# A change to a kernel

A Trainium2 kernel in raw Bass. Each change is traced through the code before it is run; then its result is given, and at the end why.

## The inputs

From the reference program:

~~~python
D_MODEL = 1024
BATCH = 1
SEQ = 512
DEPTH = 1
HEAD_DIM = 64
NSA_HEADS = 8
NSA_KV_HEADS = 2
SWA_HEADS = 8
SWA_KV_HEADS = 2
CMP_BLOCK = 32
CMP_STRIDE = 16
CMP_HIDDEN = 256
SLC_BLOCK = 64
N_SELECT = 16
NSA_WINDOW = 512
SWA_WINDOW = 128
Q_BLOCK = 128
RMS_EPS = 1e-6
NEG = -1e30
BIG = 1e30
NSA_WIDTH = NSA_HEADS * HEAD_DIM
SWA_WIDTH = SWA_HEADS * HEAD_DIM
KV_NSA = NSA_KV_HEADS * HEAD_DIM
KV_SWA = SWA_KV_HEADS * HEAD_DIM
SPLIT_SIZES = (NSA_WIDTH, 2 * KV_NSA, 2 * KV_NSA, 2 * KV_NSA, 3 * NSA_HEADS, NSA_WIDTH,
               SWA_WIDTH, 2 * KV_SWA, SWA_WIDTH, 2 * D_MODEL)
D_IN = sum(SPLIT_SIZES)
DEPTH_2 = 2
N_MIXERS = 2
N_A = (DEPTH_2 + 1) // 2
N_B = DEPTH_2 // 2
N_META = 16
EXPAND = 2
E_CONV = EXPAND * D_MODEL
CONV_WIDTH = 3
E_MLSTM = EXPAND * D_MODEL
N_HEADS = 4
DV = E_MLSTM // N_HEADS
DK = DV // 2
QK = N_HEADS * DK
CHUNK = 64
_drawn_inputs = setup_inputs
def setup_inputs(seed=0):
    out = dict(first_inputs(seed))
    for name, value in second_inputs(seed + 1).items():
        if name != "x":
            out[name + "_2"] = value
    return out
def setup_inputs(seed=0):
    import zlib
    import numpy as np
    out = dict(_drawn_inputs(seed))
    spreads = {}
    factors = {'b_ada': 2.928, 'pe_cmp_k': 45.209, 'pe_cmp_v': 8.0, 'mlstm_head_norm_w_2': 4.69}
    for name, (base, spread) in spreads.items():
        noise = np.random.default_rng([zlib.crc32(name.encode()), seed]).standard_normal(out[name].shape)
        drawn = base * np.exp(spread * noise) if base else spread * noise
        out[name] = __import__('jax').numpy.asarray(drawn.astype(out[name].dtype))
    for name, factor in factors.items():
        out[name] = (out[name] * factor).astype(out[name].dtype)
    return out
~~~

## The kernel

This version passes the check below. Parts that the changes do not touch are left out, as marked.

~~~python
import numpy as np
import concourse.bass as bass
from concourse import mybir
from concourse.alu_op_type import AluOpType as ALU
from contextlib import ExitStack, contextmanager
F32 = mybir.dt.float32
F32R = mybir.dt.float32r
ACT = mybir.ActivationFunctionType
AX = mybir.AxisListType
P = 128
D = 1024
KD = D // P
T1 = 512
META = 16
T2 = META + T1
EPS = 1e-6
NEG = -1e30
DH = 64
NH = 8
QT = T1 // P
NPAIR = NH // 2
CB, CS = 32, 16
NC = (T1 - CB) // CS + 1
WINDOW = 128
LH = 4
DK, DV = 256, 512
KE = 2 * D // P
CHUNK = 2048
TB1 = [(0, 0, T1)]
TB2 = [(0, 0, META + 256), (1, META + 256, 256)]
STILES = [(0, META)] + [(META + P * j, P) for j in range(T1 // P)]
N_ADA = 8
N_PROJ, N_CMP, N_ATT, N_WO, N_OUT = 8, 4, 16, 4, 4
N_CIN, N_COUT, N_MLSTM = 32, 8, 40
STAGES = dict(proj=N_PROJ, cmp=N_CMP, att=N_ATT, wo=N_WO, out=N_OUT,
              cin=N_CIN, cout=N_COUT, mlstm=N_MLSTM)
START = {}
for _name, _n in STAGES.items():
    START[_name] = sum(v for k, v in list(STAGES.items())[:len(START)])
N_CHUNKS = sum(STAGES.values())
SMALL = [("c", KD), ("b_ada", 24), ("g_pre", KD), ("g_post", KD), ("w_gate", 24 * KD), ("sinks", NH),
# ... lines 42 to 47 left out
    def enter(self, loop):
        self.loop, self.outer, self.n = loop, self.n, 0
# ... lines 50 to 60 left out
    def trips(self, name, count):
        for c in self.counters:
            c.enter(name)
        self.loop = name
        with self.e.bass.Fori(0, count, 1, engines=[self.e.engine]) as i:
            self.i = i
            yield i
        for c in self.counters:
            c.leave(count)
        self.loop, self.i = None, 0
    def done(self, ins, point=None, counter=None):
        c = counter or self.own
        ins.then_inc(c.sem, 1)
        c.n += 1
        if point:
            self.points[point] = (c.name, c.loop, c.n)
        return ins
# ... lines 78 to 85 left out
    def wait(self, point, lag=0):
        if point in self.known["points"]:
            name, loop, local = self.known["points"][point]
            self.e.wait_ge(self.known["sems"][name], self.value(name, loop, local, lag))
        else:
            assert not self.known["points"], point
    def after_own(self):
        if self.known["points"]:
            self.e.wait_ge(self.own.sem, self.value(self.own.name, self.loop, self.own.n))
def build(nc, known, wstream, w_ada, smalls, x_t, meta_t, w_mgate, out_t):
    points, ctx = {}, ExitStack()
    with ctx:
        def sb(name, shape, dt=F32, stack=ctx, side="left"):
            return stack.enter_context(nc.sbuf_tensor(name, [P] + list(shape), dt, side=side))
        def psum(name, shape):
            return ctx.enter_context(nc.psum_tensor(name, [P] + list(shape), F32))
        def sem(name):
            return ctx.enter_context(nc.semaphore(name))
# ... lines 104 to 114 left out
        lin = [psum("lin0", [2, 512]), psum("lin1", [2, 512])]
        aux = [psum(f"aux{i}", [512]) for i in range(4)]
# ... lines 117 to 122 left out
        ident = sb("ident", [P])
        ones = sb("ones", [P])
        tmp = sb("tmp", [2, T2])
        sq = sb("squares", [2, T2])
        ssum = sb("square_sum", [T2])
        rstd = sb("rstd", [T2])
        mask = sb("mask", [P])
# ... lines 130 to 146 left out
        def sb1(name, shape, dt=F32):
            return sb(name, shape, dt, one)
        K_C, V_C, K_S, V_S, K_W, V_W, Q_B, K_B, V_B = 4, 5, 6, 7, 8, 9, 10, 14, 15
# ... lines 150 to 192 left out
        two, conv, ml = ExitStack(), ExitStack(), ExitStack()
# ... lines 194 to 200 left out
        conv.close()
        def sb2(name, shape, dt=F32):
            return sb(name, shape, dt, ml)
        ghi = sb2("mix_hi", [4, T2], F32R)
        glo = sb2("mix_lo", [4, T2], F32R)
        qk = sb2("qk_T", [4, T2])
        v_T = sb2("v_T", [4, T2])
        v_tok = sb2("v_tok", [len(STILES), DV])
        att = sb2("att_T", [len(STILES), T2])
        oz = sb2("oz", [4, T2])
        neg_m = sb2("neg_m", [LH, T2])
        e_m = sb2("e_m", [LH, T2])
        rden = sb2("rden", [T2])
        u_c = sb2("u_c", [len(STILES), LH])
        ucur = sb2("u_head", [len(STILES)])
        hcur = sb2("head_w_cur", [4])
        ml.close()
        rows = sb("gate_rows", [7, T2], stack=two)
        wm = sb("w_mgate_raw", [KD, P], stack=two)
        wm_hi = sb("w_mgate_hi", [KD, P], F32R, two)
        wm_lo = sb("w_mgate_lo", [KD, P], F32R, two)
        sel = sb("select", [LH, P], stack=two)
        two.close()
        loops = {}
        pe_n, ch_n = Counter("pe", s_pe, known), Counter("chunk", s_chunk, known)
        act_n, dve_n = Counter("act", s_act, known), Counter("dve", s_dve, known)
        block = ctx.enter_context(nc.Block())
        @block.sync
        def _(eng):
            eng.dma_start(small_c[:], smalls).then_inc(s_small, 16)
            for c in range(N_ADA):
                eng.dma_start(ada_w[:, c, :], w_ada[c, :, :]).then_inc(s_ada[c], 16)
            for h in range(2):
                eng.dma_start(raw[h][:], wstream[h, :, :]).then_inc(raw_full[h], 16)
            with eng.bass.Fori(0, N_CHUNKS // 2 - 1, 1, engines=[eng.engine]) as i:
                for h in range(2):
                    eng.wait_ge(s_lo, i * 2 + (h + 1))
                    eng.dma_start(raw[h][:], wstream[bass.ds(i * 2 + (h + 2), 1), :, :]
                                  .rearrange("a p n -> (a p) n")).then_inc(raw_full[h], 16)
            eng.wait_ge(s_lo, N_CHUNKS - 1)
            eng.dma_start(raw[0][:], wstream[N_CHUNKS, :, :]).then_inc(raw_full[0], 16)
            eng.wait_ge(s_out, 16 * KD)
        @block.gpsimd
        def _(eng):
            eng.memset(ident[:], 0.0).then_inc(s_const, 1)
            eng.memset(ones[:], 1.0).then_inc(s_const, 1)
            eng.memset(mask[:], 0.0).then_inc(s_const, 1)
            eng.memset(eps[:], EPS).then_inc(s_const, 1)
            for h in range(NH):
                eng.memset(slopes[:, h:h + 1], 2.0 ** -(8.0 * (h + 1) / NH)).then_inc(s_const, 1)
            eng.memset(seen[:], 1.0).then_inc(s_const, 1)
            eng.iota(dist[:], [[1, T1]], base=-(T1 - P), channel_multiplier=-1,
                     allow_small_or_imprecise_dtypes=True).then_inc(s_const, 1)
            eng.iota(dist_c[:], [[-P, QT], [CS, 32]], base=CB - 1, channel_multiplier=-1,
                     allow_small_or_imprecise_dtypes=True).then_inc(s_const, 1)
            eng.wait_ge(s_const, 15)
            eng.affine_select(out=ident[:], in_=ident[:], compare_op=ALU.not_equal, fill=1.0, base=0,
                              pattern=[[-1, P]], channel_multiplier=1).then_inc(s_const, 1)
            eng.affine_select(out=mask[:], in_=mask[:], compare_op=ALU.is_ge, fill=NEG, base=0,
                              pattern=[[1, P]], channel_multiplier=-1).then_inc(s_const, 1)
            eng.affine_select(out=seen[:], in_=seen[:], compare_op=ALU.is_ge, fill=0.0, base=-(CB - 1),
                              pattern=[[0, 1]], channel_multiplier=1).then_inc(s_const, 1)
            eng.affine_select(out=dist[:], in_=dist[:], compare_op=ALU.is_ge, fill=NEG, base=T1 - P,
                              pattern=[[-1, T1]], channel_multiplier=1).then_inc(s_const, 1)
            eng.affine_select(out=dist_c[:], in_=dist_c[:], compare_op=ALU.is_ge, fill=NEG, base=-(CB - 1),
                              pattern=[[P, QT], [-CS, 32]], channel_multiplier=1).then_inc(s_const, 1)
            eng.wait_ge(s_const, 20)
            eng.affine_select(out=dist_w[:], in_=dist[:, T1 - 2 * P:T1], compare_op=ALU.is_gt, fill=NEG,
                              base=0, pattern=[[1, 2 * P]], channel_multiplier=-1).then_inc(s_const, 1)
            with eng.bass.Fori(0, N_CHUNKS // 2, 1, engines=[eng.engine]) as i:
                for h in range(2):
                    eng.wait_ge(s_hi, i * 2 + (h + 1))
                    eng.tensor_tensor(wlo[h][:], raw[h][:], whi[h][:].bitcast(F32), ALU.subtract).then_inc(s_lo, 1)
            eng.wait_ge(s_hi, N_CHUNKS + 1)
            eng.tensor_tensor(wlo[0][:], raw[0][:], whi[0][:].bitcast(F32), ALU.subtract).then_inc(s_lo, 1)
        def chunk_lands_and_splits(a, per, first):
            h = first % 2
            a.e.wait_ge(raw_full[h], a.i * (8 * per) + 16 * (first // 2 + 1) if per else 16 * (first // 2 + 1))
            if per:
                a.e.wait_ge(s_chunk, a.i * per + (N_ADA + first - 1))
            elif first > 1:
                a.e.wait_ge(s_chunk, N_ADA + first - 1)
            a.e.activation(whi[h][:], raw[h][:], ACT.Copy).then_inc(s_hi, 1)
        def all_chunks(a, stage):
            a.e.wait_ge(s_chunk, N_ADA + START[stage] + STAGES[stage])
        def chunk_ready(t, per, first):
            t.e.wait_ge(s_lo, t.i * per + (first + 1) if per else first + 1)
        def group(t, half, col, stride, kts, outs, hi_of, lo_of, point=None, chunk_end=False, ks=None, ready=None):
            ks = range(kts) if ks is None else ks
            n = 3 * ks[0]
            for k in ks:
                if ready:
                    t.wait(f"{ready}{k}")
                c0 = k * stride + col
                for w, x in ((whi, hi_of), (whi, lo_of), (wlo, hi_of)):
                    for o, (_, t0, cnt) in outs:
                        ins = t.e.matmul(o, w[half][:, c0:c0 + P], x(k, t0, cnt), start=(n == 0),
                                         stop=(n == 3 * kts - 1))
                    n += 1
            if n == 3 * kts:
                t.done(ins, point, ch_n if chunk_end else None)
        def lin_outs(slot, tbs):
            return [(lin[slot][:, b, 0:n], (b, t0, n)) for b, t0, n in tbs]
        def x_hi(k, t0, n):
            return xhi[:, k, t0:t0 + n]
        def x_lo(k, t0, n):
            return xlo[:, k, t0:t0 + n]
        def norm_squares_act(a, nm, src, t0, n, tiles, ready=None):
            for k in range(tiles):
                if ready:
                    a.wait(f"{ready}{k}")
                if k >= 2:
                    a.wait(f"{nm}_add{k - 2}")
                a.done(a.e.activation(sq[:, k % 2, 0:n], src(k, t0, n), ACT.Square), f"{nm}_sq{k}")
        def norm_adds_dve(v, nm, n, tiles):
            for k in range(tiles):
                v.wait(f"{nm}_sq{k}")
                if k == 1:
                    v.done(v.e.tensor_tensor(ssum[:, 0:n], sq[:, 0, 0:n], sq[:, 1, 0:n], ALU.add), f"{nm}_add1")
                elif k > 1:
                    v.after_own()
                    v.done(v.e.tensor_tensor(ssum[:, 0:n], ssum[:, 0:n], sq[:, k % 2, 0:n], ALU.add), f"{nm}_add{k}")
                else:
                    points[f"{nm}_add0"] = (v.own.name, v.loop, v.own.n + 1)
        def norm_total_pe(t, nm, tbs, tiles, banks=(2, 3)):
            t.wait(f"{nm}_add{tiles - 1}")
            for (b, t0, n), bank in zip(tbs, banks):
                t.done(t.e.matmul(aux[bank][:, 0:n], ones[:], ssum[:, t0:t0 + n], start=True, stop=True),
                       f"{nm}_tot{b}")
        def norm_root_act(a, nm, tbs, width, banks=(2, 3)):
            for (b, t0, n), bank in zip(tbs, banks):
                a.wait(f"{nm}_tot{b}")
                a.done(a.e.activation(rstd[:, t0:t0 + n], aux[bank][:, 0:n], ACT.Sqrt, bias=eps[:], scale=1.0 / width),
                       f"{nm}_root")
        def norm_invert_dve(v, nm, n):
            v.wait(f"{nm}_root")
            v.done(v.e.reciprocal(rstd[:, 0:n], rstd[:, 0:n]), f"{nm}_rstd")
            v.after_own()
        def norm_apply_dve(v, nm, src, t0, n, weight):
            def low(k):
                v.wait(f"{nm}_hi{k}")
                v.done(v.e.tensor_tensor(xlo[:, k, 0:n], tmp[:, k % 2, 0:n], xhi[:, k, 0:n].bitcast(F32), ALU.subtract),
                       f"{nm}_lo{k}")
            for k in range(KD):
                v.after_own()
                v.done(v.e.scalar_tensor_tensor(tmp[:, k % 2, 0:n], src(k, t0, n), weight(k), rstd[:, 0:n],
                                                ALU.mult, ALU.mult), f"{nm}_n{k}")
                if k >= 1:
                    low(k - 1)
            low(KD - 1)
# ... lines 351 to 354 left out
        def residual(k, t0, n):
            return res[:, k, t0:t0 + n]
        v_banks = [aux[2], aux[3], lin[0][:, 1, :]]
        def att_banks(e):
            return (aux[0], aux[1], aux[2]) if e == 0 else (aux[3], lin[0][:, 1, :], lin[1][:, 1, :])
        def v_of(tile, j, e):
            return proj[:, tile, P * j + e * DH:P * j + (e + 1) * DH]
        SBLOCKS = [(b, max(STILES[j][0], t0), t0 + n - max(STILES[j][0], t0), j)
                   for b, t0, n in TB2 for j in range(len(STILES)) if STILES[j][0] < t0 + n]
        PAIR = [(e * DH, e * DH + DH) for e in range(2)]
        @block.tensor
        def _(eng):
            t = Engine(eng, [pe_n, ch_n], known, points)
# ... lines 368 to 434 left out
            with t.trips("att", NPAIR):
# ... lines 436 to 551 left out
            for b, t0, n in TB2:
                m = 0
                for k in range(KD):
                    for w, x in ((wm_hi, xhi), (wm_hi, xlo), (wm_lo, xhi)):
                        ins = eng.matmul(aux[b][:, 0:n], w[:, k, :], x[:, k, t0:t0 + n], start=(m == 0), stop=(m == 3 * KD - 1))
                        m += 1
            t.done(ins, "mgates")
            t.wait("rows_done")
            t.wait("rows_em")
            for x in range(2):
                for h in range(LH):
                    for b, t0, n in TB2:
                        q = (x * LH + h) * 2 + b
                        if q >= 2:
                            t.wait(f"bc_ev{q - 2}")
                        t.done(eng.matmul(aux[2 + b][:, 0:n], sel[0:LH, h, :], rows[0:LH, 5 + x, t0:t0 + n],
                                          start=True, stop=True), f"bc{q}")
            for j, (s0, ln) in enumerate(STILES):
                ins = eng.transpose(aux[0][0:ln, LH * j:LH * j + LH], rows[0:LH, 4, s0:s0 + ln], ident[0:LH, 0:LH])
            t.done(ins, "u_T")
            t.wait("ml_ready")
            with t.trips("mlstm", LH):
                def projections(chunks):
                    for c in chunks:
                        chunk_ready(t, 10, START["mlstm"] + c)
                        for g in range(2):
                            j = 2 * c + g
                            t.wait(f"ml_ev{j - 2}" if j >= 2 else f"mlo_ev{6 + j}", 0 if j >= 2 else 1)
                            group(t, c % 2, g * P, 256, KD, lin_outs(g, TB2), x_hi, x_lo, f"ml_g{j}", g == 1)
                projections(range(4))
                t.wait("ml_ev7")
                q = 0
                for j, (s0, ln) in enumerate(STILES):
                    if j >= 2:
                        t.wait(f"vtk{j - 2}")
                    else:
                        t.wait("hn_root", 1)
                    for vt in range(4):
                        ins = eng.transpose(aux[2 + j % 2][0:ln, P * vt:P * vt + P], v_T[:, vt, s0:s0 + ln], ident[:])
                    t.done(ins, f"vtr{j}")
                for q, (b, t0, n, j) in enumerate(SBLOCKS):
                    s0, ln = STILES[j]
                    if q >= 2:
                        t.wait(f"st_ev{q - 2}")
                    for k in range(2):
                        ins = eng.matmul(aux[q % 2][0:ln, 0:n], qk[:, 2 + k, s0:s0 + ln], qk[:, k, t0:t0 + n],
                                         start=(k == 0), stop=(k == 1))
                    t.done(ins, f"st{q}")
                projections(range(4, 6))
                t.wait(f"st_ev{len(SBLOCKS) - 1}")
                t.wait(f"vtk{len(STILES) - 1}")
                for x in range(5):
                    for b, t0, n in TB2:
                        q = 2 * x + b
                        if x >= 1:
                            t.wait(f"h_ev{q - 2}")
                        js = [j for j, (s0, _) in enumerate(STILES) if s0 < t0 + n]
                        for j in js:
                            s0, ln = STILES[j]
                            f = max(s0, t0)
                            w = ones[0:ln, :] if x == 0 else v_tok[0:ln, j, P * (x - 1):P * x]
                            ins = eng.matmul(aux[2 + b][:, f - t0:n], w, att[0:ln, j, f:t0 + n],
                                             start=(j == 0), stop=(j == js[-1]))
                        t.done(ins, f"h{q}")
                projections(range(6, 7))
                norm_total_pe(t, "hn", TB2, 4)
                projections(range(7, 8))
                t.wait("g_lo3")
                for c in range(8, 10):
                    chunk_ready(t, 10, START["mlstm"] + c)
                    for g in range(4):
                        j = 4 * (c - 8) + g
                        t.wait(f"mlo_ev{j - 2}" if j >= 2 else f"ml_ev{14 + j}")
                        group(t, c % 2, g * P, 512, 4, lin_outs(g % 2, TB2), lambda k, t0, n: ghi[:, k, t0:t0 + n],
                              lambda k, t0, n: glo[:, k, t0:t0 + n], f"mlo_g{j}", g == 3)
            norm_total_pe(t, "n4", TB1, KD)
            loops.update({(c.name, k): v for c in (pe_n, ch_n) for k, v in c.loops.items()})
        @block.scalar
        def _(eng):
            a = Engine(eng, [act_n], known, points)
            act = eng.activation
            eng.dma_start(res[:, :, META:T2], x_t).then_inc(s_x, 16)
            eng.dma_start(res[:, :, 0:META], meta_t).then_inc(s_x, 16)
# ... lines 635 to 658 left out
            with a.trips("att", NPAIR):
                def exps(s):
                    i, e = divmod(s, 2)
                    keys, w0 = P * (i + 1), 1056 + (P if i == 0 else 0)
                    a.wait(f"max{s}")
                    spans = [(1024, 1024 + NC), (0, keys), (512, 512 + keys), (w0, 1313)]
                    for x, (p0, p1) in enumerate(spans):
                        a.done(act(probs[e][:, p0:p1], probs[e][:, p0:p1], ACT.Exp, bias=nmaxs[:, e, x:x + 1],
                                   accum_out=prob_ss[:, e, x:x + 1]), f"exp{s}")
                for s in range(2 * QT):
# ... lines 669 to 679 left out
                    if c in (0, 1, 2):
                        if g == 1:
                            eng.wait_ge(s_chunk, a.i * 4 + (N_ADA + START["att"] + c + 1))
                        else:
                            a.wait(f"att_g{s}")
# ... lines 685 to 715 left out
            norm_high_act(a, "n2b", T2)
            def slot_full(stage, per, c, g, point):
                if g == 1:
                    eng.wait_ge(s_chunk, a.i * per + (N_ADA + START[stage] + c + 1))
                else:
                    a.wait(point)
# ... lines 722 to 747 left out
            a.wait("rows_f")
            a.done(act(rows[0:LH, 2, :], rows[0:LH, 1, :], ACT.Abs))
            a.after_own()
            a.done(act(rows[0:LH, 2, :], rows[0:LH, 2, :], ACT.Exp, scale=-1.0))
            a.after_own()
            a.done(act(rows[0:LH, 2, :], rows[0:LH, 2, :], ACT.Ln, bias=1.0), "rows_ln")
            a.wait("rows_m")
            a.done(act(rows[0:LH, 6, :], rows[0:LH, 6, :], ACT.Exp, scale=-1.0), "rows_em")
            with a.trips("mlstm", LH):
                def evacs(c):
                    for g in range(2):
                        j = 2 * c + g
                        slot_full("mlstm", 10, c, g, f"ml_g{j}")
                        if j < 4:
                            dst = qk[:, j, :]
                        elif j < 8:
                            dst = v_T[:, j - 4, :]
                        elif j < 12:
                            dst = oz[:, j - 8, :]
                        if j >= 12:
                            a.wait(f"oz{j - 13}" if j > 12 else "g_lo3", 0 if j > 12 else 1)
                            for b, t0, n in TB2:
                                a.done(act(tmp[:, 0, t0:t0 + n], lin[g][:, b, 0:n], ACT.Tanh, scale=0.5), f"z_ml{j - 12}")
                        else:
                            fn = ACT.Tanh if j >= 8 else ACT.Copy
                            for b, t0, n in TB2:
                                a.done(act(dst[:, t0:t0 + n], lin[g][:, b, 0:n], fn, scale=0.5 if j >= 8 else 1.0),
                                       f"ml_ev{j}")
                for c in range(4):
                    chunk_lands_and_splits(a, 10, START["mlstm"] + c + 1)
                    if c == 0:
                        a.wait("g_lo3", 1)
                    evacs(c)
                a.wait("masked")
                for j, (s0, ln) in enumerate(STILES):
                    if s0 + ln < T2:
                        a.done(act(att[0:ln, j, s0 + ln:T2], neg_m[0:ln, bass.ds(a.i, 1), s0 + ln:T2]
                                   .rearrange("p a n -> p (a n)"), ACT.Exp, bias=ucur[0:ln, j:j + 1]))
                    a.done(act(att[0:ln, j, s0:s0 + ln], att[0:ln, j, s0:s0 + ln], ACT.Exp, bias=ucur[0:ln, j:j + 1]),
                           f"decay{j}")
                for c in (4, 5):
                    chunk_lands_and_splits(a, 10, START["mlstm"] + c + 1)
                    evacs(c)
                for b, t0, n in TB2:
                    a.wait(f"h{b}")
                    a.done(act(rden[:, t0:t0 + n], aux[2 + b][:, 0:n], ACT.Abs), f"h_ev{b}")
                chunk_lands_and_splits(a, 10, START["mlstm"] + 7)
                norm_squares_act(a, "hn", lambda k, t0, n: v_T[:, k, t0:t0 + n], 0, T2, 4, "h_done")
                evacs(6)
                chunk_lands_and_splits(a, 10, START["mlstm"] + 8)
                norm_root_act(a, "hn", TB2, DV)
                evacs(7)
                chunk_lands_and_splits(a, 10, START["mlstm"] + 9)
                for k in range(4):
                    a.wait(f"g{k}")
                    a.done(act(ghi[:, k, :], tmp[:, 1, :], ACT.Copy), f"g_hi{k}")
                chunk_lands_and_splits(a, 10, START["mlstm"] + 10)
            a.wait("mlo_ev7")
            norm_squares_act(a, "n4", residual, META, T1, KD)
            norm_root_act(a, "n4", TB1, D)
            for k in range(KD):
                a.wait(f"out_t{k}")
# ... lines 810 to 812 left out
        def _(eng):
            v = Engine(eng, [dve_n], known, points)
            tt, ts, stt, copy = eng.tensor_tensor, eng.tensor_scalar, eng.scalar_tensor_tensor, eng.tensor_copy
            def move(out, src):
                return ts(out, src, 1.0, None, ALU.mult)
            def flat(ap):
                return ap.rearrange("p a n -> p (a n)")
            eng.wait_ge(s_small, 16)
# ... lines 821 to 855 left out
            def tile_full(stage, per, c, last, point):
                if last:
                    eng.wait_ge(s_chunk, v.i * per + (N_ADA + START[stage] + c + 1) if per
                                else N_ADA + START[stage] + c + 1)
                else:
                    v.wait(point)
# ... lines 862 to 883 left out
            for s, tile in enumerate((V_S, V_W, V_B)):
                v.wait(f"vt{s}")
                v.done(copy(proj[:, tile, :], v_banks[s][:, 0:T1]), f"vtok{s}")
            v.wait("gate_th")
# ... lines 888 to 903 left out
            with v.trips("att", NPAIR):
# ... lines 905 to 965 left out
                        tile_full("att", 4, c, g == 1, f"att_g{s}")
# ... lines 967 to 1040 left out
            norm_invert_dve(v, "n3", T2)
            norm_apply_dve(v, "n3b", residual, 0, T2, lambda k: norm_c[:, 1, k:k + 1])
            eng.wait_ge(s_x2, 32)
            v.done(copy(wm_hi[:], wm[:]))
            for h in range(LH):
                v.done(ts(sel[0:LH, h, :], ones[0:LH, :], ident[0:LH, h:h + 1], None, ALU.mult))
            v.after_own()
            v.done(tt(wm_lo[:], wm[:], wm_hi[:].bitcast(F32), ALU.subtract), "wm_split")
            v.done(eng.memset(rows[0:LH, 5, :], 0.0))
            v.done(eng.memset(u_c[:], 0.0))
            row = [rows[0:LH, r, :] for r in range(7)]
            v.wait("mgates")
            for b, t0, n in TB2:
                v.done(ts(rows[0:LH, 0, t0:t0 + n], aux[b][0:LH, 0:n], mb_c[0:LH, :], None, ALU.add))
                v.done(ts(rows[0:LH, 1, t0:t0 + n], aux[b][32:32 + LH, 0:n], mb_c[32:32 + LH, :], None, ALU.add), "rows_f")
            v.after_own()
            v.done(ts(row[3], row[1], 0.0, None, ALU.min))
# ... lines 1058 to 1062 left out
            v.after_own()
            v.done(tt(row[4], row[0], row[1], ALU.subtract))
            v.after_own()
            v.done(eng.tensor_tensor_scan(row[3], row[4], row[5], 0.0, ALU.max, ALU.max))
            v.after_own()
            v.done(tt(row[6], row[1], row[3], ALU.add), "rows_m")
            v.done(ts(row[5], row[3], -1.0, None, ALU.mult), "rows_done")
            for x, dst in enumerate((neg_m, e_m)):
                for h in range(LH):
                    for b, t0, n in TB2:
                        q = (x * LH + h) * 2 + b
                        v.wait(f"bc{q}")
                        v.done(copy(dst[:, h, t0:t0 + n], aux[2 + b][:, 0:n]), f"bc_ev{q}")
            v.wait("u_T")
            for j, (s0, ln) in enumerate(STILES):
                v.done(copy(u_c[0:ln, j, :], aux[0][0:ln, LH * j:LH * j + LH]), "ml_ready")
            v.after_own()
            with v.trips("mlstm", LH):
                hd = bass.ds(v.i, 1)
                v.done(move(ucur[:], u_c[:, :, hd].rearrange("p j a -> p (j a)")))
                v.done(move(hcur[:], head_c[:, bass.ds(v.i * 4, 4)]))
                for j, (s0, ln) in enumerate(STILES):
                    v.done(tt(att[0:ln, j, s0:s0 + ln], flat(neg_m[0:ln, hd, s0:s0 + ln]), mask[0:ln, 0:ln], ALU.add), "masked")
                for j, (s0, ln) in enumerate(STILES):
                    v.wait(f"vtr{j}")
                    v.done(copy(v_tok[0:ln, j, :], aux[2 + j % 2][0:ln, :]), f"vtk{j}")
                v.wait(f"decay{len(STILES) - 1}")
                for q, (b, t0, n, j) in enumerate(SBLOCKS):
                    ln = STILES[j][1]
                    v.wait(f"st{q}")
                    v.after_own()
                    v.done(stt(att[0:ln, j, t0:t0 + n], att[0:ln, j, t0:t0 + n], DK ** -0.5, aux[q % 2][0:ln, 0:n],
                               ALU.mult, ALU.mult), f"st_ev{q}")
                v.wait("h_ev1")
                v.done(tt(rden[:], rden[:], flat(e_m[:, hd, :]), ALU.max))
                v.after_own()
                v.done(eng.reciprocal(rden[:], rden[:]))
                v.after_own()
                for x in range(1, 5):
                    for b, t0, n in TB2:
                        v.wait(f"h{2 * x + b}")
                        v.done(tt(v_T[:, x - 1, t0:t0 + n], aux[2 + b][:, 0:n], rden[:, t0:t0 + n], ALU.mult),
                               f"h_ev{2 * x + b}")
                    points[f"h_done{x - 1}"] = ("dve", "mlstm", v.own.n)
                norm_adds_dve(v, "hn", T2, 4)
                v.after_own()
                def output_gates(k):
                    v.wait(f"z_ml{k}")
                    for b, t0, n in TB2:
                        v.done(stt(sq[:, 1, t0:t0 + n], tmp[:, 0, t0:t0 + n], 1.0, lin[k % 2][:, b, 0:n], ALU.add, ALU.mult),
                               f"ml_ev{12 + k}")
                    v.after_own()
                    v.done(stt(oz[:, k, :], oz[:, k, :], 1.0, sq[:, 1, :], ALU.add, ALU.mult), f"oz{k}")
                    v.after_own()
                output_gates(0)
                output_gates(1)
                norm_invert_dve(v, "hn", T2)
                output_gates(2)
                output_gates(3)
                for k in range(4):
                    v.after_own()
                    v.done(stt(tmp[:, 1, :], v_T[:, k, :], hcur[:, k:k + 1], rstd[:], ALU.mult, ALU.mult))
                    v.after_own()
                    v.done(stt(tmp[:, 1, :], tmp[:, 1, :], 0.25, oz[:, k, :], ALU.mult, ALU.mult), f"g{k}")
                    v.wait(f"g_hi{k}")
                    v.done(tt(glo[:, k, :], tmp[:, 1, :], ghi[:, k, :].bitcast(F32), ALU.subtract), f"g_lo{k}")
                    v.after_own()
                for j in range(KD):
                    c, g = divmod(j, 4)
                    tile_full("mlstm", 10, 8 + c, g == 3, f"mlo_g{j}")
                    for b, t0, n in TB2:
                        v.done(tt(res[:, j, t0:t0 + n], res[:, j, t0:t0 + n], lin[j % 2][:, b, 0:n], ALU.add), f"mlo_ev{j}")
            norm_adds_dve(v, "n4", T1, KD)
            norm_invert_dve(v, "n4", T1)
# ... lines 1137 to 1142 left out
def lay_out(i):
    def chunks(w, cols):
        k, n = w.shape
        return w.reshape(k // P, P, n // cols, cols).transpose(2, 1, 0, 3).reshape(n // cols, P, k // P * cols)
# ... lines 1147 to 1150 left out
    def per_partition(a):
        return np.ascontiguousarray(a.reshape(-1, P).T)
# ... lines 1153 to 1181 left out
    def tiles(w):
        return np.ascontiguousarray(w.reshape(-1, P, w.shape[1]).transpose(1, 0, 2))
    def twice(a):
        return np.concatenate([a, a], 0)
# ... lines 1186 to 1197 left out
def kernel(**inputs):
# ... lines 1199 to 1203 left out
    for _ in range(2):
        nc = _bacc.Bacc("TRN2", target_bir_lowering=False, num_devices=1)
        args = {n: nc.dram_tensor(n, a.shape, _mybir.dt.from_np(a.dtype), kind="ExternalInput").ap()
                for n, a in arrays.items()}
        out = nc.dram_tensor("out_t", (D, T1), _mybir.dt.float32, kind="ExternalOutput").ap()
# ... lines 1209 to 1213 left out
~~~

## The check

Each version is built for the chip and then run in the instruction-level simulator with its race detector on. The run must end, and the outputs must be finite and agree with the reference within bounds. A version can fail by a data race, a semaphore race, a deadlock, NaN or inf, wrong values, a read of memory that it has not written, or a refusal by the build. The simulator fills memory that was never written with NaN and refuses most reads of bytes that still belong to an earlier tile.

## Change 1, to the kernel above

~~~diff
--- before.py
+++ after.py
@@ -208,18 +208,17 @@
         v_tok = sb2("v_tok", [len(STILES), DV])
         att = sb2("att_T", [len(STILES), T2])
         oz = sb2("oz", [4, T2])
-        neg_m = sb2("neg_m", [LH, T2])
-        e_m = sb2("e_m", [LH, T2])
+        neg_m = sb2("neg_m", [T2])
+        e_m = sb2("e_m", [T2])
         rden = sb2("rden", [T2])
-        u_c = sb2("u_c", [len(STILES), LH])
         ucur = sb2("u_head", [len(STILES)])
+        head_row = sb2("head_row", [P])
         hcur = sb2("head_w_cur", [4])
+        rows = sb2("gate_rows", [7, T2])
         ml.close()
-        rows = sb("gate_rows", [7, T2], stack=two)
         wm = sb("w_mgate_raw", [KD, P], stack=two)
         wm_hi = sb("w_mgate_hi", [KD, P], F32R, two)
         wm_lo = sb("w_mgate_lo", [KD, P], F32R, two)
-        sel = sb("select", [LH, P], stack=two)
         two.close()
         loops = {}
         pe_n, ch_n = Counter("pe", s_pe, known), Counter("chunk", s_chunk, known)
@@ -361,6 +360,10 @@
             return proj[:, tile, P * j + e * DH:P * j + (e + 1) * DH]
         SBLOCKS = [(b, max(STILES[j][0], t0), t0 + n - max(STILES[j][0], t0), j)
                    for b, t0, n in TB2 for j in range(len(STILES)) if STILES[j][0] < t0 + n]
+        gbuf = [tmp[:, 1, :], sq[:, 0, :]]
+        U_COL = 300
+        def h_banks(x):
+            return aux[2:4] if x % 2 == 0 else aux[0:2]
         PAIR = [(e * DH, e * DH + DH) for e in range(2)]
         @block.tensor
         def _(eng):
@@ -556,74 +559,78 @@
                         ins = eng.matmul(aux[b][:, 0:n], w[:, k, :], x[:, k, t0:t0 + n], start=(m == 0), stop=(m == 3 * KD - 1))
                         m += 1
             t.done(ins, "mgates")
-            t.wait("rows_done")
-            t.wait("rows_em")
-            for x in range(2):
-                for h in range(LH):
-                    for b, t0, n in TB2:
-                        q = (x * LH + h) * 2 + b
-                        if q >= 2:
-                            t.wait(f"bc_ev{q - 2}")
-                        t.done(eng.matmul(aux[2 + b][:, 0:n], sel[0:LH, h, :], rows[0:LH, 5 + x, t0:t0 + n],
-                                          start=True, stop=True), f"bc{q}")
-            for j, (s0, ln) in enumerate(STILES):
-                ins = eng.transpose(aux[0][0:ln, LH * j:LH * j + LH], rows[0:LH, 4, s0:s0 + ln], ident[0:LH, 0:LH])
-            t.done(ins, "u_T")
-            t.wait("ml_ready")
             with t.trips("mlstm", LH):
-                def projections(chunks):
+                def projections(chunks, after_first=None):
                     for c in chunks:
                         chunk_ready(t, 10, START["mlstm"] + c)
                         for g in range(2):
                             j = 2 * c + g
                             t.wait(f"ml_ev{j - 2}" if j >= 2 else f"mlo_ev{6 + j}", 0 if j >= 2 else 1)
                             group(t, c % 2, g * P, 256, KD, lin_outs(g, TB2), x_hi, x_lo, f"ml_g{j}", g == 1)
-                projections(range(4))
-                t.wait("ml_ev7")
-                q = 0
+                            if g == 0 and after_first:
+                                after_first()
+                projections(range(1))
+                t.wait("rows_done")
+                t.wait("head_row")
+                t.wait("hn_root", 1)
+                for x in range(2):
+                    for b, t0, n in TB2:
+                        eng.matmul(aux[2 * x + b][:, 0:n], head_row[0:LH, :], rows[0:LH, 5 + x, t0:t0 + n],
+                                   start=True, stop=True)
                 for j, (s0, ln) in enumerate(STILES):
-                    if j >= 2:
-                        t.wait(f"vtk{j - 2}")
-                    else:
-                        t.wait("hn_root", 1)
-                    for vt in range(4):
-                        ins = eng.transpose(aux[2 + j % 2][0:ln, P * vt:P * vt + P], v_T[:, vt, s0:s0 + ln], ident[:])
-                    t.done(ins, f"vtr{j}")
+                    ins = eng.matmul(aux[3][0:ln, U_COL + j:U_COL + j + 1], rows[0:LH, 4, s0:s0 + ln],
+                                     head_row[0:LH, 0:1], start=True, stop=True)
+                t.done(ins, "bc")
+                projections(range(1, 3))
+                t.wait("ml_ev3")
+                t.wait("bc_ev_act")
+                t.wait("bc_ev_dve")
                 for q, (b, t0, n, j) in enumerate(SBLOCKS):
                     s0, ln = STILES[j]
-                    if q >= 2:
-                        t.wait(f"st_ev{q - 2}")
+                    if q >= 4:
+                        t.wait(f"st_ev{q - 4}")
                     for k in range(2):
-                        ins = eng.matmul(aux[q % 2][0:ln, 0:n], qk[:, 2 + k, s0:s0 + ln], qk[:, k, t0:t0 + n],
+                        ins = eng.matmul(aux[q % 4][0:ln, 0:n], qk[:, 2 + k, s0:s0 + ln], qk[:, k, t0:t0 + n],
                                          start=(k == 0), stop=(k == 1))
                     t.done(ins, f"st{q}")
-                projections(range(4, 6))
-                t.wait(f"st_ev{len(SBLOCKS) - 1}")
+                projections(range(3, 5))
+                t.wait("ml_ev7")
+                for j, (s0, ln) in enumerate(STILES):
+                    t.wait(f"vtk{j - 4}" if j >= 4 else f"st_ev{len(SBLOCKS) - 1}")
+                    for vt in range(4):
+                        ins = eng.transpose(aux[j % 4][0:ln, P * vt:P * vt + P], v_T[:, vt, s0:s0 + ln], ident[:])
+                    t.done(ins, f"vtr{j}")
+                projections(range(5, 6))
                 t.wait(f"vtk{len(STILES) - 1}")
                 for x in range(5):
                     for b, t0, n in TB2:
                         q = 2 * x + b
-                        if x >= 1:
-                            t.wait(f"h_ev{q - 2}")
+                        if x >= 2:
+                            t.wait(f"h_ev{q - 4}")
                         js = [j for j, (s0, _) in enumerate(STILES) if s0 < t0 + n]
                         for j in js:
                             s0, ln = STILES[j]
                             f = max(s0, t0)
                             w = ones[0:ln, :] if x == 0 else v_tok[0:ln, j, P * (x - 1):P * x]
-                            ins = eng.matmul(aux[2 + b][:, f - t0:n], w, att[0:ln, j, f:t0 + n],
+                            ins = eng.matmul(h_banks(x)[b][:, f - t0:n], w, att[0:ln, j, f:t0 + n],
                                              start=(j == 0), stop=(j == js[-1]))
                         t.done(ins, f"h{q}")
-                projections(range(6, 7))
-                norm_total_pe(t, "hn", TB2, 4)
+                projections(range(6, 7), after_first=lambda: norm_total_pe(t, "hn", TB2, 4))
                 projections(range(7, 8))
-                t.wait("g_lo3")
-                for c in range(8, 10):
-                    chunk_ready(t, 10, START["mlstm"] + c)
-                    for g in range(4):
-                        j = 4 * (c - 8) + g
-                        t.wait(f"mlo_ev{j - 2}" if j >= 2 else f"ml_ev{14 + j}")
-                        group(t, c % 2, g * P, 512, 4, lin_outs(g % 2, TB2), lambda k, t0, n: ghi[:, k, t0:t0 + n],
-                              lambda k, t0, n: glo[:, k, t0:t0 + n], f"mlo_g{j}", g == 3)
+                def out_tile(j, **more):
+                    group(t, (j // 4) % 2, (j % 4) * P, 512, 4, lin_outs(j % 2, TB2), lambda k, t0, n: ghi[:, k, t0:t0 + n],
+                          lambda k, t0, n: glo[:, k, t0:t0 + n], f"mlo_g{j}", j % 4 == 3, **more)
+                chunk_ready(t, 10, START["mlstm"] + 8)
+                for j in range(2):
+                    t.wait(f"ml_ev{14 + j}")
+                    out_tile(j, ks=range(3), ready="g_lo")
+                for j in range(2):
+                    out_tile(j, ks=range(3, 4), ready="g_lo")
+                for j in range(2, KD):
+                    if j == 4:
+                        chunk_ready(t, 10, START["mlstm"] + 9)
+                    t.wait(f"mlo_ev{j - 2}")
+                    out_tile(j)
             norm_total_pe(t, "n4", TB1, KD)
             loops.update({(c.name, k): v for c in (pe_n, ch_n) for k, v in c.loops.items()})
         @block.scalar
@@ -751,56 +758,57 @@
             a.done(act(rows[0:LH, 2, :], rows[0:LH, 2, :], ACT.Exp, scale=-1.0))
             a.after_own()
             a.done(act(rows[0:LH, 2, :], rows[0:LH, 2, :], ACT.Ln, bias=1.0), "rows_ln")
-            a.wait("rows_m")
-            a.done(act(rows[0:LH, 6, :], rows[0:LH, 6, :], ACT.Exp, scale=-1.0), "rows_em")
             with a.trips("mlstm", LH):
                 def evacs(c):
                     for g in range(2):
                         j = 2 * c + g
                         slot_full("mlstm", 10, c, g, f"ml_g{j}")
-                        if j < 4:
-                            dst = qk[:, j, :]
-                        elif j < 8:
-                            dst = v_T[:, j - 4, :]
-                        elif j < 12:
-                            dst = oz[:, j - 8, :]
-                        if j >= 12:
-                            a.wait(f"oz{j - 13}" if j > 12 else "g_lo3", 0 if j > 12 else 1)
-                            for b, t0, n in TB2:
-                                a.done(act(tmp[:, 0, t0:t0 + n], lin[g][:, b, 0:n], ACT.Tanh, scale=0.5), f"z_ml{j - 12}")
-                        else:
-                            fn = ACT.Tanh if j >= 8 else ACT.Copy
-                            for b, t0, n in TB2:
-                                a.done(act(dst[:, t0:t0 + n], lin[g][:, b, 0:n], fn, scale=0.5 if j >= 8 else 1.0),
-                                       f"ml_ev{j}")
-                for c in range(4):
+                        dst = qk[:, j, :] if j < 4 else v_T[:, j - 4, :] if j < 8 else oz[:, j - 8, :]
+                        fn = ACT.Tanh if j >= 8 else ACT.Copy
+                        for b, t0, n in TB2:
+                            a.done(act(dst[:, t0:t0 + n], lin[g][:, b, 0:n], fn, scale=0.5 if j >= 8 else 1.0),
+                                   f"ml_ev{j}")
+                def gate_tanh(k):
+                    slot_full("mlstm", 10, 6 + k // 2, k % 2, f"ml_g{12 + k}")
+                    a.wait(f"ml_ev{11 + k}" if k else "g_lo3", 0 if k else 1)
+                    for b, t0, n in TB2:
+                        a.done(act(tmp[:, 0, t0:t0 + n], lin[k % 2][:, b, 0:n], ACT.Tanh, scale=0.5), f"z_ml{k}")
+                for c in range(8):
                     chunk_lands_and_splits(a, 10, START["mlstm"] + c + 1)
+                    if c == 2:
+                        a.wait("g_lo3", 1)
+                    if c < 6:
+                        evacs(c)
                     if c == 0:
-                        a.wait("g_lo3", 1)
-                    evacs(c)
-                a.wait("masked")
-                for j, (s0, ln) in enumerate(STILES):
-                    if s0 + ln < T2:
-                        a.done(act(att[0:ln, j, s0 + ln:T2], neg_m[0:ln, bass.ds(a.i, 1), s0 + ln:T2]
-                                   .rearrange("p a n -> p (a n)"), ACT.Exp, bias=ucur[0:ln, j:j + 1]))
-                    a.done(act(att[0:ln, j, s0:s0 + ln], att[0:ln, j, s0:s0 + ln], ACT.Exp, bias=ucur[0:ln, j:j + 1]),
-                           f"decay{j}")
-                for c in (4, 5):
-                    chunk_lands_and_splits(a, 10, START["mlstm"] + c + 1)
-                    evacs(c)
-                for b, t0, n in TB2:
-                    a.wait(f"h{b}")
-                    a.done(act(rden[:, t0:t0 + n], aux[2 + b][:, 0:n], ACT.Abs), f"h_ev{b}")
-                chunk_lands_and_splits(a, 10, START["mlstm"] + 7)
-                norm_squares_act(a, "hn", lambda k, t0, n: v_T[:, k, t0:t0 + n], 0, T2, 4, "h_done")
-                evacs(6)
-                chunk_lands_and_splits(a, 10, START["mlstm"] + 8)
-                norm_root_act(a, "hn", TB2, DV)
-                evacs(7)
+                        a.wait("bc")
+                        for b, t0, n in TB2:
+                            a.done(act(e_m[:, t0:t0 + n], aux[2 + b][:, 0:n], ACT.Exp, scale=-1.0), "bc_ev_act")
+                    if c == 1:
+                        a.wait("masked")
+                        for j, (s0, ln) in enumerate(STILES):
+                            if s0 + ln < T2:
+                                a.done(act(att[0:ln, j, s0 + ln:T2], neg_m[0:ln, s0 + ln:T2], ACT.Exp,
+                                           bias=ucur[0:ln, j:j + 1]))
+                            a.done(act(att[0:ln, j, s0:s0 + ln], att[0:ln, j, s0:s0 + ln], ACT.Exp,
+                                       bias=ucur[0:ln, j:j + 1]), f"decay{j}")
+                    if c == 5:
+                        for b, t0, n in TB2:
+                            a.wait(f"h{b}")
+                            a.done(act(rden[:, t0:t0 + n], h_banks(0)[b][:, 0:n], ACT.Abs), f"h_ev{b}")
+                    if c == 6:
+                        norm_squares_act(a, "hn", lambda k, t0, n: v_T[:, k, t0:t0 + n], 0, T2, 4, "h_done")
+                        gate_tanh(0)
+                        norm_root_act(a, "hn", TB2, DV)
+                        gate_tanh(1)
+                    if c == 7:
+                        for k in range(4):
+                            if k == 2:
+                                gate_tanh(2)
+                            if k == 3:
+                                gate_tanh(3)
+                            a.wait(f"g{k}")
+                            a.done(act(ghi[:, k, :], gbuf[k % 2], ACT.Copy), f"g_hi{k}")
                 chunk_lands_and_splits(a, 10, START["mlstm"] + 9)
-                for k in range(4):
-                    a.wait(f"g{k}")
-                    a.done(act(ghi[:, k, :], tmp[:, 1, :], ACT.Copy), f"g_hi{k}")
                 chunk_lands_and_splits(a, 10, START["mlstm"] + 10)
             a.wait("mlo_ev7")
             norm_squares_act(a, "n4", residual, META, T1, KD)
@@ -1042,12 +1050,10 @@
             norm_apply_dve(v, "n3b", residual, 0, T2, lambda k: norm_c[:, 1, k:k + 1])
             eng.wait_ge(s_x2, 32)
             v.done(copy(wm_hi[:], wm[:]))
-            for h in range(LH):
-                v.done(ts(sel[0:LH, h, :], ones[0:LH, :], ident[0:LH, h:h + 1], None, ALU.mult))
             v.after_own()
             v.done(tt(wm_lo[:], wm[:], wm_hi[:].bitcast(F32), ALU.subtract), "wm_split")
             v.done(eng.memset(rows[0:LH, 5, :], 0.0))
-            v.done(eng.memset(u_c[:], 0.0))
+            v.done(eng.memset(ucur[:], 0.0))
             row = [rows[0:LH, r, :] for r in range(7)]
             v.wait("mgates")
             for b, t0, n in TB2:
@@ -1065,68 +1071,73 @@
             v.after_own()
             v.done(eng.tensor_tensor_scan(row[3], row[4], row[5], 0.0, ALU.max, ALU.max))
             v.after_own()
-            v.done(tt(row[6], row[1], row[3], ALU.add), "rows_m")
+            v.done(tt(row[6], row[1], row[3], ALU.add))
             v.done(ts(row[5], row[3], -1.0, None, ALU.mult), "rows_done")
-            for x, dst in enumerate((neg_m, e_m)):
-                for h in range(LH):
-                    for b, t0, n in TB2:
-                        q = (x * LH + h) * 2 + b
-                        v.wait(f"bc{q}")
-                        v.done(copy(dst[:, h, t0:t0 + n], aux[2 + b][:, 0:n]), f"bc_ev{q}")
-            v.wait("u_T")
-            for j, (s0, ln) in enumerate(STILES):
-                v.done(copy(u_c[0:ln, j, :], aux[0][0:ln, LH * j:LH * j + LH]), "ml_ready")
             v.after_own()
             with v.trips("mlstm", LH):
                 hd = bass.ds(v.i, 1)
-                v.done(move(ucur[:], u_c[:, :, hd].rearrange("p j a -> p (j a)")))
+                v.done(ts(head_row[0:LH, :], ones[0:LH, :], ident[0:LH, hd], None, ALU.mult), "head_row")
                 v.done(move(hcur[:], head_c[:, bass.ds(v.i * 4, 4)]))
+                v.wait("bc")
+                for b, t0, n in TB2:
+                    v.done(copy(neg_m[:, t0:t0 + n], aux[b][:, 0:n]))
+                s0, ln = STILES[0]
+                v.done(copy(ucur[0:ln, 0:1], aux[3][0:ln, U_COL:U_COL + 1]))
+                v.done(copy(ucur[:, 1:], aux[3][:, U_COL + 1:U_COL + len(STILES)]), "bc_ev_dve")
+                v.after_own()
                 for j, (s0, ln) in enumerate(STILES):
-                    v.done(tt(att[0:ln, j, s0:s0 + ln], flat(neg_m[0:ln, hd, s0:s0 + ln]), mask[0:ln, 0:ln], ALU.add), "masked")
-                for j, (s0, ln) in enumerate(STILES):
-                    v.wait(f"vtr{j}")
-                    v.done(copy(v_tok[0:ln, j, :], aux[2 + j % 2][0:ln, :]), f"vtk{j}")
+                    v.done(tt(att[0:ln, j, s0:s0 + ln], neg_m[0:ln, s0:s0 + ln], mask[0:ln, 0:ln], ALU.add), "masked")
                 v.wait(f"decay{len(STILES) - 1}")
                 for q, (b, t0, n, j) in enumerate(SBLOCKS):
                     ln = STILES[j][1]
                     v.wait(f"st{q}")
                     v.after_own()
-                    v.done(stt(att[0:ln, j, t0:t0 + n], att[0:ln, j, t0:t0 + n], DK ** -0.5, aux[q % 2][0:ln, 0:n],
+                    v.done(stt(att[0:ln, j, t0:t0 + n], att[0:ln, j, t0:t0 + n], DK ** -0.5, aux[q % 4][0:ln, 0:n],
                                ALU.mult, ALU.mult), f"st_ev{q}")
+                for j, (s0, ln) in enumerate(STILES):
+                    v.wait(f"vtr{j}")
+                    v.done(copy(v_tok[0:ln, j, :], aux[j % 4][0:ln, :]), f"vtk{j}")
                 v.wait("h_ev1")
-                v.done(tt(rden[:], rden[:], flat(e_m[:, hd, :]), ALU.max))
+                v.done(tt(rden[:], rden[:], e_m[:], ALU.max))
                 v.after_own()
                 v.done(eng.reciprocal(rden[:], rden[:]))
                 v.after_own()
                 for x in range(1, 5):
                     for b, t0, n in TB2:
                         v.wait(f"h{2 * x + b}")
-                        v.done(tt(v_T[:, x - 1, t0:t0 + n], aux[2 + b][:, 0:n], rden[:, t0:t0 + n], ALU.mult),
+                        v.done(tt(v_T[:, x - 1, t0:t0 + n], h_banks(x)[b][:, 0:n], rden[:, t0:t0 + n], ALU.mult),
                                f"h_ev{2 * x + b}")
                     points[f"h_done{x - 1}"] = ("dve", "mlstm", v.own.n)
                 norm_adds_dve(v, "hn", T2, 4)
                 v.after_own()
-                def output_gates(k):
+                def z_gate(k):
                     v.wait(f"z_ml{k}")
                     for b, t0, n in TB2:
                         v.done(stt(sq[:, 1, t0:t0 + n], tmp[:, 0, t0:t0 + n], 1.0, lin[k % 2][:, b, 0:n], ALU.add, ALU.mult),
                                f"ml_ev{12 + k}")
                     v.after_own()
-                    v.done(stt(oz[:, k, :], oz[:, k, :], 1.0, sq[:, 1, :], ALU.add, ALU.mult), f"oz{k}")
-                    v.after_own()
-                output_gates(0)
-                output_gates(1)
+                def low_g(k):
+                    v.wait(f"g_hi{k}")
+                    v.done(tt(glo[:, k, :], gbuf[k % 2], ghi[:, k, :].bitcast(F32), ALU.subtract), f"g_lo{k}")
+                z_gate(0)
+                v.done(stt(oz[:, 0, :], oz[:, 0, :], 1.0, sq[:, 1, :], ALU.add, ALU.mult))
                 norm_invert_dve(v, "hn", T2)
-                output_gates(2)
-                output_gates(3)
+                z_gate(1)
+                v.done(stt(oz[:, 1, :], oz[:, 1, :], 1.0, sq[:, 1, :], ALU.add, ALU.mult))
                 for k in range(4):
                     v.after_own()
-                    v.done(stt(tmp[:, 1, :], v_T[:, k, :], hcur[:, k:k + 1], rstd[:], ALU.mult, ALU.mult))
-                    v.after_own()
-                    v.done(stt(tmp[:, 1, :], tmp[:, 1, :], 0.25, oz[:, k, :], ALU.mult, ALU.mult), f"g{k}")
-                    v.wait(f"g_hi{k}")
-                    v.done(tt(glo[:, k, :], tmp[:, 1, :], ghi[:, k, :].bitcast(F32), ALU.subtract), f"g_lo{k}")
-                    v.after_own()
+                    v.done(stt(v_T[:, k, :], v_T[:, k, :], hcur[:, k:k + 1], rstd[:], ALU.mult, ALU.mult))
+                    v.after_own()
+                    if k >= 2:
+                        v.done(stt(v_T[:, k, :], oz[:, k, :], 1.0, v_T[:, k, :], ALU.add, ALU.mult))
+                        if k == 2:
+                            low_g(1)
+                        z_gate(k)
+                    v.done(stt(gbuf[k % 2], v_T[:, k, :], 0.25, sq[:, 1, :] if k >= 2 else oz[:, k, :], ALU.mult, ALU.mult),
+                           f"g{k}")
+                    if k != 1:
+                        low_g(k)
+                v.after_own()
                 for j in range(KD):
                     c, g = divmod(j, 4)
                     tile_full("mlstm", 10, 8 + c, g == 3, f"mlo_g{j}")
~~~

### Trace

1. The hunks, in order.
 - Allocation: `neg_m` and `e_m` shrink to one head, `u_c` and `sel` go, `head_row` is added, and `rows` moves from stack `two` to stack `ml`.
 - Helpers: `gbuf = [tmp[:, 1, :], sq[:, 0, :]]`, `U_COL = 300`, `h_banks`.
 - Tensor: broadcasts move into the loop (aux 0..3), scores and transposes use four banks, h alternates bank pairs, and the first two output tiles are split over k.
 - Scalar: `e_m` is now an Exp out of PSUM, the decays move to c=1, and the z tanh becomes `gate_tanh`.
 - Vector: `sel` is removed, `head_row` is built per head, `neg_m`/`ucur` are copied from PSUM, and the gate arithmetic is reordered.

2. Space and aliasing. `ml.close()` precedes `wm`, so stack `two` reuses the start of `ml`. Now `wm`, `wm_hi` and `wm_lo` take 3 × 4096 = 12288 bytes, over `ghi` (8448) and part of `glo` (ending at 16896). Does a loop write hit them early? `mgates` is their last reader; `rows_done` follows `mgates`, the PE waits for it, and `ghi` is written only after `g0`. `rows` and `ucur` lie beyond 12288 and survive the loop. The `ml` growth is 14784 + 512 − 12672 − 80 = 2544 bytes. The whole total and the issue point of the `wm` DMA are in lines left out.

3. `head_row`: `ts(head_row[0:LH, :], ones[0:LH, :], ident[0:LH, hd], None, ALU.mult)`. Row h becomes ones and the other three rows zero, which is the old `sel[:, h, :]`. The new element is a pointer scalar at a register-held column. The old code staged `hcur` and `ucur` at static addresses. The Trainium skill's scalar-operand page allows a [P, 1] pointer scalar of any 1/2/4-byte dtype, and does not say whether its address may come from a register. A residual build risk remains. Next-trip overwrite is ordered: DVE waited for `bc` in the trip before.

4. Broadcast matmuls. x=0 writes aux[0] (272 columns) and aux[1] (256); x=1 writes aux[2] and aux[3]. The u columns are aux[3] 300..304, past 256. Could `start=True` of those five damage the 256 columns? The Trainium skill's PSUM page says only bits are cleared, not data, and nothing accumulates afterwards. The u product contracts four rows with a one-hot column, so it yields row h of `rows[0:LH, 4]` by partition, as the transpose plus `hd` selection did. Before trip 0, `rows_done` covers the reads of aux[0..1] by `rows_f`. In later trips `hn_root` lag 1 follows the hn sums, hence all h evacuations, so all four banks are free.

5. Values of `e_m`. Formerly exp(−rows 6) was computed and broadcast; now rows 6 is broadcast and ACT applies scale −1. `rows[6]` is written on DVE ahead of the increment named `rows_done`, so the PE sees it. `value` is left out, so how it resolves a pre-loop point inside a loop is not shown.

6. `ucur`. Column 0 gets partitions 0..15; `memset(ucur[:], 0.0)` covers the rest. Columns 1..4 get all partitions. Decays read `ucur[0:ln, j]` after `masked`, which follows the copies and `after_own`. No unwritten byte is read.

7. Bank sharing after `bc`. ACT reads `aux[2 + b][:, 0:n]` for `e_m`, so aux[3] columns 0..255; DVE reads aux[0], aux[1], then aux[3] columns 300..304. Both wait only for `bc`. Is that ordered? No: nothing orders ACT's second Exp against the `ucur` copies. The bytes are disjoint and both are reads, so no value can be lost to a write. The Trainium skill's PSUM page says, however, that two engines reading one bank × quadrant at once collide on silicon. As estimated, DVE spends about 0.8 µs on 272 + 256 PSUM columns first, while ACT's two Exps take about 0.37 µs each, so overlap is marginal unless ACT starts late. It stays open as a risk.

8. Scores. `SBLOCKS` has 3 + 5 = 8 entries. q=0..3 use aux 0..3 after `bc_ev_act` and `bc_ev_dve`; q=4 waits for `st_ev0`, and q=7 waits for `st_ev3`. DVE waits for `decay4`; ACT makes the decays at c=1 after `masked`, which needs only `bc`. The PE issues `bc` after chunk 0, and ACT waits for it after `evacs(0)`. No cycle arises.

9. Transposes. j=0..3 wait for `st_ev7`, j=4 for `vtk0`. DVE does the `st_ev` series and then the `vtk` series, the same order. `ml_ev7` needs chunk 3; its split is issued at c=2, before that trip's `evacs`. The `g_lo3` lag now precedes c=2, where `v_T` is first rewritten; `evacs(0)` and `evacs(1)` rewrite only `qk`, whose last reader is the PE's earlier score matmuls. The move holds.

10. h. x=0 uses aux[2..3], x=1 aux[0..1], both after `vtk4`. x=2 waits for `h_ev0`/`h_ev1` (ACT Abs at c=5), x=3 for `h_ev2`/`h_ev3`, x=4 for `h_ev4`/`h_ev5`. DVE and ACT read through the same `h_banks`. The hn totals in aux[2..3] follow `hn_add3`, after `h_ev8` and `h_ev9`.

11. Chunks 6 and 7. PE: j=12, hn totals, j=13, then j=14 waits for `ml_ev12`. ACT at c=6: squares, `gate_tanh(0)`, root, `gate_tanh(1)` on chunk 6. DVE: `z_gate(0)`, invert, `z_gate(1)`. Each wait points backwards. At c=7 ACT's split for chunk 8 needs chunk 6 done, which has happened by `gate_tanh(1)`.

12. The gate loop. k=0: g0, ACT `g_hi0`, `low_g(0)`. k=1: g1 into sq[:,0]. k=2: `low_g(1)` waits for `g_hi1`, then `z_gate(2)` waits for `z_ml2`; ACT emits `g_hi1`, then `gate_tanh(2)`. k=3: `z_gate(3)` needs `z_ml3`; ACT emits it after `g_hi2`, which needs only g2. No cycle. tmp[:,0] is protected by `ml_ev{11+k}` for k≥1 and by the last trip's `g_lo3` for k=0. gbuf[0] is rewritten after `low_g(0)`, and gbuf[1] after `low_g(1)`. sq[:,0] was last read by the hn adds, earlier on DVE, and the next trip's squares wait behind `g_lo3`.

13. Gate arithmetic. k<2: v·w·rstd·0.25·(o+1)·z. k≥2: v·w·rstd, times (o+1), times 0.25·z. Both equal the old product. `after_own`, or for `low_g(k)` the wait for `g_hi{k}`, sits between each dependent pair; `z_gate` includes an `after_own`, covering the `v_T` rewrite.

14. Output tiles. j=0 and 1 run n=0..8, then n starts at 9 for k=3: `start` only at n=0, `done` at 12. The open groups are in lin[0] and lin[1], separate banks. `ml_ev14` and `ml_ev15` come from `z_gate(2)` and `z_gate(3)`, which do not wait on these matmuls. j=3 and j=7 end chunks. START of mlstm is 76, even, so `(j // 4) % 2` selects chunks 8 and 9 correctly; chunk 9's split follows `g_hi3`.

15. Weighing. The riskiest new access is the shared aux[3]: ACT and DVE both read it after `bc` with no order. Its bytes are disjoint reads, and the PE's next write there is closed by `t.wait("bc_ev_act")` and `t.wait("bc_ev_dve")`. Second is the register-held pointer scalar `ident[0:LH, hd]`. Neither becomes a certain failure from the printed lines; values and waits agree elsewhere. The forecast is a pass, with moderate doubt.

Verdict before the run: it passes the check (chance of passing: 60 in 100).

### Result

The version failed with a data race.

~~~text
PsumBankConflict: PSUM bank conflict (core 0): Activation READ(aux3) and the earlier DVE READ(aux3) both use PSUM bank 7, partitions 0-31, and nothing orders them: the earlier instruction is DVE instruction #1132 and engine Activation is only synchronized with DVE instructions through #1127.
Prior Instruction I-6165 : DVE TensorCopy out=[dt.float32@u_head_set+1:[[5, 128], [1, 4]]] in=[dt.float32@aux3_set+301:[[512, 128], [1, 4]]]  update:S[dve]++1
Current Instruction I-4446 : ACT Activation out=[dt.float32@e_m_set+272:[[528, 128], [1, 256]]] in=[dt.float32@aux3_set:[[512, 128], [1, 256]], 0, -1, 0] func=ActivationFunctionType.Exp  update:S[act]++1
~~~

## Trying a fix

Step 7 found this. Bank 7 is `aux3`: DVE's I-6165 (#1132) reads columns 301..304 for `ucur`, ACT's I-4446 columns 0..255 for `e_m`, knowing DVE only through #1127. Moving the u columns to `aux[1]`, read only by DVE, removes the sharing without a wait.

~~~diff
--- before.py
+++ after.py
@@ -579,5 +579,5 @@
                                    start=True, stop=True)
                 for j, (s0, ln) in enumerate(STILES):
-                    ins = eng.matmul(aux[3][0:ln, U_COL + j:U_COL + j + 1], rows[0:LH, 4, s0:s0 + ln],
+                    ins = eng.matmul(aux[1][0:ln, U_COL + j:U_COL + j + 1], rows[0:LH, 4, s0:s0 + ln],
                                      head_row[0:LH, 0:1], start=True, stop=True)
                 t.done(ins, "bc")
@@ -1083,6 +1083,6 @@
                     v.done(copy(neg_m[:, t0:t0 + n], aux[b][:, 0:n]))
                 s0, ln = STILES[0]
-                v.done(copy(ucur[0:ln, 0:1], aux[3][0:ln, U_COL:U_COL + 1]))
-                v.done(copy(ucur[:, 1:], aux[3][:, U_COL + 1:U_COL + len(STILES)]), "bc_ev_dve")
+                v.done(copy(ucur[0:ln, 0:1], aux[1][0:ln, U_COL:U_COL + 1]))
+                v.done(copy(ucur[:, 1:], aux[1][:, U_COL + 1:U_COL + len(STILES)]), "bc_ev_dve")
                 v.after_own()
                 for j, (s0, ln) in enumerate(STILES):
~~~

After `bc`, DVE reads only aux[0] and aux[1], and ACT only aux[2] and aux[3]. In aux[1] the broadcast fills columns 0..255, so 300..304 are free, and `bc_ev_dve` still precedes the scores. Counts and space stay unchanged. The run stopped before the rest of the loop, so a hidden fault in the scores, h sums or gates remains possible; their printed waits agree, which makes a pass likely. Chance of passing: 85 in 100.

The patched version passed the check.

The pass confirms that moving the u columns ends the unordered sharing; no chip ran it. This cures the fault, adds no wait and gives up nothing of the change; `aux[0]`, whose broadcast ends at column 271, would also do. The forecast's "DVE reads only aux[0] and aux[1]" holds only until the scores: DVE then reads `aux[q % 4][0:ln, 0:n]`, all four banks.

## Why change 1 failed

The Trainium skill's PSUM page decides the case: two engines may not access one bank × quadrant at the same time, reads against reads included, whatever the columns. Before the change DVE alone evacuated both the broadcasts and the u transposes, so no second engine read those results. A chip could raise `PSUM_COLLISION` and return wrong data if the reads overlapped; whether they do was not run.

The trace in hindsight. Step 7 reached the fault and then misjudged it. It wrote that "nothing orders ACT's second Exp against the `ucur` copies" and cited the collision rule for reads, yet ended "It stays open as a risk". It leaned on disjoint bytes and on an estimate of 0.8 µs against 0.37 µs. Ordering does not depend on durations, and the check counts an unordered pair of accesses by two engines to one PSUM bank and quadrant as a data race.

Step 15 leaned again on "Its bytes are disjoint reads", which is true but orders nothing. It then cited `t.wait("bc_ev_act")` and `t.wait("bc_ev_dve")`, but those hold the PE's next write and do not order these two reads by ACT and DVE against each other. Its sentence "Neither becomes a certain failure from the printed lines" was false for the aux[3] pair: after `a.wait("bc")` the printed code has no DVE wait before ACT reads `aux[2 + b]`.

Step 3's doubt about `ident[0:LH, hd]` as a pointer scalar was not borne out: the patched version keeps it and passes.

To carry over. When a change splits the evacuation of PSUM between ScalarE and VectorE, list each reader's bank and quadrant, and either give the two engines separate banks or quadrants, or make sure that their accesses to the same bank and quadrant are ordered, even for reads of disjoint columns; estimated timings and waits that hold only the PE's next write do not supply that order.
